# A change to a kernel

A Trainium2 kernel in raw Bass. Each change is traced through the code before it is run; then its result is given, and at the end why.

## The inputs

From the reference program:

~~~python
D_MODEL = 1024
BATCH = 1
SEQ = 1024
DEPTH = 1
DEC_BATCH = 8
DEC_SEQ = 1
PAST_LEN = 1024
PAGE_SIZE = 128
A_HEADS = 4
A_DK = 128
A_DV = 128
A_WIDTH = A_HEADS * A_DK
A_CHUNK = 64
B_WIDTH = 512
B_BLOCKS = 8
B_BW = B_WIDTH // B_BLOCKS
CONV_W = 4
LRU_C = 8.0
C_HEADS = 8
C_KV_HEADS = 2
C_GROUP = C_HEADS // C_KV_HEADS
C_DH = 64
C_WIDTH = C_HEADS * C_DH
CMP_LEN = 32
CMP_STRIDE = 16
SLC_BLK = 64
SLC_TOPN = 16
WINDOW = 512
Q_BLK = 128
SLC_QBLK = 32
ROPE_THETA = 10000.0
ATT_SCALE = C_DH ** -0.5
N_BRANCH = 3
BR_WIDTH = 512
C_KV_COLS = 6 * C_KV_HEADS * C_DH
IN_SIZES = (A_WIDTH, A_WIDTH, A_WIDTH, A_WIDTH, B_WIDTH, B_WIDTH, C_WIDTH, C_KV_COLS, 3 * C_HEADS, C_WIDTH, N_BRANCH * D_MODEL)
N_IN = sum(IN_SIZES)
ALPHA = (2 * DEPTH) ** 0.25
BETA = (8 * DEPTH) ** -0.25
LN_EPS = 1e-5
NEG_INF = -1e30
FORCED_SCORE = 1e9
kernel_name = 'hybrid_hgrn2_rglru_nsa_decoder_step'
~~~

The reference program's inputs, by name, type and shape:

~~~text
x_prompt: float32 [1, 1024, 1024]
x_sample: float32 [8, 1, 1024]
c_prompt: float32 [1, 1024]
c_sample: float32 [8, 1024]
cache_nsa_kv: float32 [1, 80, 128, 4, 2, 64]
page_table: int32 [8, 8]
state_win_kv: float32 [1, 8, 512, 2, 2, 64]
state_hgrn: float32 [1, 8, 4, 128, 128]
state_rglru: float32 [1, 8, 512]
state_conv: float32 [1, 8, 3, 512]
ada_w: float32 [1, 1024, 3072]
ada_b: float32 [1, 3072]
w_in: float32 [1, 1024, 7960]
a_lb: float32 [1, 512]
a_norm_g: float32 [1, 512]
b_conv_w: float32 [1, 4, 512]
b_conv_b: float32 [1, 512]
b_gate_a_w: float32 [1, 8, 64, 64]
b_gate_a_b: float32 [1, 512]
b_gate_x_w: float32 [1, 8, 64, 64]
b_gate_x_b: float32 [1, 512]
b_lambda: float32 [1, 512]
c_cmp_pos: float32 [1, 2, 32, 64]
c_cmp_w1: float32 [1, 2, 2048, 64]
c_cmp_w2: float32 [1, 2, 64, 64]
w_branch: float32 [1, 3, 512, 1024]
w_out: float32 [1, 1024, 1024]
ln_g: float32 [1, 1024]
ln_b: float32 [1, 1024]
~~~

## The kernel

This version passes the check below. Parts that the changes do not touch are left out, as marked.

~~~python
import concourse.bass as bass
from concourse import mybir
F32 = mybir.dt.float32
F32R = mybir.dt.float32r
BF16 = mybir.dt.bfloat16
I32 = mybir.dt.int32
ALU = mybir.AluOpType
ACT = mybir.ActivationFunctionType
AX = mybir.AxisListType.X
MUL, ADD, SUB, MAX, MIN = ALU.mult, ALU.add, ALU.subtract, ALU.max, ALU.min
P = 128
D = 1024
KT = D // P
NS = 8
T = 1024
NT = T // P
TC = NS + T
CH = TC // 3
# ... lines 19 to 36 left out
O_H = 0
# ... lines 38 to 40 left out
O_W = O_RAW + 3 * 1024
O_F = O_W + 8192
# ... lines 43 to 82 left out
class Ring:
    def __init__(self, nc, ctx, name, slots):
        self.full = ctx.enter_context(nc.semaphore(name + "_full"))
        self.free = ctx.enter_context(nc.semaphore(name + "_free"))
# ... lines 87 to 93 left out
    def acquire(self, eng):
        if self.p - self.p0 >= self.pslots:
            eng.wait_ge(self.free, self.p - self.pslots + 1)
        self.p += 1
        return (self.p - self.p0 - 1) % self.pslots
    def take(self, eng):
        self.c += 1
        eng.wait_ge(self.full, self.c)
        return (self.c - self.c0 - 1) % self.cslots
class Steps:
    def __init__(self, eng, own):
        self.eng, self.own, self.n = eng, own, {}
    def fire(self, ins, sem):
        ins.then_inc(sem, 1)
        self.n[sem.name] = self.n.get(sem.name, 0) + 1
        return self.n[sem.name]
    def mark(self, sem):
        self.eng.sem_inc(sem, 1)
        self.n[sem.name] = self.n.get(sem.name, 0) + 1
    def __call__(self, ins, sem=None):
        sem = sem or self.own
        self.eng.wait_ge(sem, self.fire(ins, sem))
# ... lines 116 to 135 left out
U_CZ, U_A, U_G, U_B, U_BG, U_M = 6, 8, 16, 18, 22, 23
U_BR = [U_M + i + (i > 9) for i in range(12)]
U_OUT = [U_M + 10, U_M + 13, U_M + 14, U_M + 15]
GATES = [(n, dt) for n in MERGE for dt in range(8)]
SGATES = range(6, 24)
GCH = 3 * len(SGATES)
# ... lines 142 to 148 stand in the diff
    return plan
GP = gate_chunks()
def attention_units():
    u = []
# ... lines 153 to 166 left out
def scores_due(u):
    def ahead(w):
        return min(w + 2, len(AU) - 1) if w + 2 < len(AU) and AU[w + 2][1] < 4 else min(w + 1, len(AU) - 1)
    first = ahead(u - 1) + 1 if u else 1
    return range(first, ahead(u) + 1)
def layer_program(nc, ctx, a, o):
    def sb(name, off, shape, dt=F32, parts=P):
        n = 1
        for x in shape:
            n *= x
        size = n * (2 if dt == BF16 else 4)
        assert 4 * off + size <= 4 * END, (name, off, size)
        t = nc.alloc_sbuf_tensor_at(name, [parts] + list(shape), dt, offset=BASE + 4 * off)
        return t[tuple([slice(None)] * (len(shape) + 1))]
    def sem(name):
        return ctx.enter_context(nc.semaphore(name))
    ps = ctx.enter_context(nc.psum_tensor("ps", [P, 8, 512], F32))
    H = [sb("h_hi", O_H, [KT, TC], F32R), sb("h_lo", O_H + KT * TC, [KT, TC], F32R)]
    Hf = [x.bitcast(F32) for x in H]
    G = sb("const_g", O_G, [GN])
    ID = G[:, 0:128]
    o_ = O_G + GN
    MOD = sb("mod", o_, [24, 9]); o_ += 216
# ... lines 190 to 203 left out
    halves_before = [0]
    for u in UNITS:
        halves_before.append(halves_before[-1] + u[2])
    halves_plain = halves_before[U_CZ]
    for u in range(U_CZ + 1, len(halves_before)):
        halves_before[u] += len(SGATES)
# ... lines 210 to 213 left out
          for i in range(3)]
    VB = sb("vs_spread", O_RAW + 2048, [NS, P])
    GST = sb("gate_stage", O_RAW + 2048, [2, CH])
    WX = [[sb("wx%d_%s" % (i, x), O_F + 8256 + 4128 * i + 2048 * j, [8, 256], F32R) for j, x in enumerate(("hi", "lo"))]
# ... lines 218 to 226 stand in the diff
        if u in U_OUT:
            return (WS[0], WX[0], WS[1], WX[1])[U_OUT.index(u)]
        return WS[u % 2]
# ... lines 230 to 236 stand in the diff
    PRMR = sb("prmr", o_ + 2048, [P], parts=60)
    CSTR = sb("cstr", o_ + 2176, [W], parts=32)
    MODR = sb("mod_rows", O_F + 16384, [2 * D], parts=9)
    GROW = sb("gate_rows", O_F + 8192, [D], parts=9)
    GBI = sb("gate_bias", O_F + 8192 + 1024, [D], parts=9)
    CT = sb("ct", O_F + 20224 + 1536, [8, 9])
    HRS = sb("hrs", o_ + 2760, [8, 8])
    POSR = sb("posr", o_ + 2832, [2, HD], parts=64)
    KV = sb("kv", O_F, [NT, 768])
    KTT = sb("kt", O_F + 6144, [4, T])
    QRT = sb("qrt", O_F + 10240, [4, T])
    CC = sb("const_c", O_F + 14336, [1792])
    QT = sb("qt", O_F + 16128, [4, T])
    o_ = O_F + 20224
# ... lines 251 to 257 left out
    CGT = sb("cgt", O_F + 5 * 768, [TC], parts=24)
# ... lines 259 to 266 left out
    o_ = O_F
# ... lines 268 to 271 left out
    KST = sb("kst", o_, [T]); o_ += 1024
# ... lines 273 to 275 left out
    assert o_ <= O_F + 16128
    o_ = O_F + 20224
# ... lines 278 to 322 left out
    SGA = sb("sga", o_, [TC]); o_ += TC
# ... lines 324 to 327 left out
    CA = sb("const_a", O_F + 1152 + 5280, [2176])
    STS = sb("sts", O_CS, [NS, P])
    OT = sb("ot", O_CS + 1024, [TC])
    ATT = sb("att", O_CS + 2056, [2, P])
    YH = [sb("y_hi", O_F, [4, TC], F32R), sb("y_lo", O_F + 4 * TC, [4, TC], F32R)]
    o_ = O_F + 8 * TC
    BXP = sb("bxp", o_, [2, 8 + 3 + T]); o_ += 2 * 1040
    BZ = sb("bz", o_, [2, TC]); o_ += 2 * TC
    BU = sb("bu", o_, [2, TC]); o_ += 2 * TC
    BR = sb("br", o_, [TC]); o_ += TC
    BI = sb("bi", o_, [TC]); o_ += TC
    BA = sb("ba", o_, [TC]); o_ += TC
    BT = sb("bt", o_, [TC]); o_ += TC
    BHS = sb("bhs", o_, [TC]); o_ += TC
# ... lines 342 to 345 left out
    YC = [sb("yc_hi", O_H, [4, TC], F32R), sb("yc_lo", O_H + 4 * TC, [4, TC], F32R)]
    ACC = sb("acc", O_F + 8 * TC, [8, TC])
    o_ = O_F + 16 * TC
    TMM = sb("tmm", o_, [CH]); o_ += CH
    YST = sb("yst", o_, [TC * 2]); o_ += 2 * TC
    SGM = [sb("sgm%d" % i, O_CS + TC * i if i < 2 else o_ + TC * (i - 2), [TC]) for i in range(4)]
    o_ += 2 * TC
# ... lines 353 to 355 left out
    XRL = sb("xrl", O_F, [3, D])
    RR = sb("rr", O_F + 3072, [2, D])
    YY = sb("yy", O_F + 5120, [2, D])
    LNG = sb("lng", O_F + 7168, [D])
    LNB = sb("lnb", O_F + 16 * TC, [D])
    BST = sb("bst", O_F + 16 * TC + 1024, [2, 6])
    BAG = sb("bag", O_F + 16 * TC + 1040, [4])
    scratch = [nc.dram_tensor("y_spill%d" % n, [P, 4, TC], F32, kind="Internal").ap() for n in range(2)]
    vs_rows = nc.dram_tensor("vs_rows", [4, NS * P], F32, kind="Internal").ap()
    gate_dram = nc.dram_tensor("gate_spill", [len(GATES), P, TC], F32, kind="Internal").ap()
# ... lines 366 to 372 stand in the diff
    gw_in = [sem("gw_in%d" % i) for i in range(2)]
    pg_in = [sem("pg_in%d" % i) for i in range(2)]
    pgc_in = [sem("pgc_in%d" % i) for i in range(2)]
    sg_in, sg_before = pg_in + pgc_in, [12 * 16 * NS // 2] * 2 + [16 * 16 * NS // 2] * 2
    outs = sem("outs")
    gate_full, gate_free = sem("gate_full"), sem("gate_free")
    gate_out = [sem("gate_out%d" % i) for i in range(2)]
    spilled = sem("spilled")
    half_split = sem("half_split")
    w_used = sem("w_used")
    own = {n: sem("own_" + n) for n in ("act", "dve", "pool")}
    kv_out = []
    def ring(name, slots):
        return Ring(nc, ctx, name, slots)
    ev = {}
    def e(name):
        if name not in ev:
# ... lines 390 to 397 stand in the diff
    ta = ring("ta", 1)
    tv = ring("tv", 1)
    sa = ring("sa", 1)
    sv, base = tr, {}
    pz = ring("pz", 4)
    tz = tq
    pq = ring("pq", 2)
    pf = ring("pf", 2)
    y_sent = [sem("y_sent%d" % i) for i in range(2)]
# ... lines 407 to 413 left out
    def yc_transposes(pe, t):
        pe.wait_ge(e("yc_tok"), t)
        b = tz.acquire(pe)
        for i in range(4):
            last = nc.tensor.transpose(ps[:, 4 + b, P * i:P * i + P], YTK[:, (t - 1) % 2, P * i:P * i + P], ID)
        last.then_inc(tz.full, 1)
    def yc_out(act, st, t):
        q = tz.take(act)
# ... lines 422 to 431 left out
    out_order = [(0, 0), (1, 0), (0, 1), (1, 1)] + [(t, half) for t in range(2, 9) for half in range(2)]
    block = ctx.enter_context(nc.Block())
    @block.sync
    def _(sp):
# ... lines 436 to 439 left out
        for k, src in ((0, a["c_sample"]), (8, a["c_prompt"])):
            sp.dma_start(C9[k:k + src.shape[0], :], src).then_inc(ld["g"], 16)
        sp.dma_start(G, const_g).then_inc(ld["g"], 16)
        r = 0
        for n in ("ada_b", "a_norm_g", "b_conv_w", "b_conv_b", "b_gate_a_b", "b_gate_x_b", "b_lambda"):
            src = a[n]
            src = (src[0] if len(src.shape) == 2 else src[0].rearrange("w c -> (w c)")).rearrange("(j p) -> j p", p=P)
            sp.dma_start(PRMR[r:r + src.shape[0], :], src).then_inc(ld["g"], 16)
            r += src.shape[0]
        sp.dma_start(CSTR[0:24, :], a["state_conv"][0].rearrange("b w c -> (b w) c")).then_inc(ld["g"], 16)
        sp.dma_start(CSTR[24:32, :], a["state_rglru"][0]).then_inc(ld["g"], 16)
        for h in range(2):
            sp.dma_start(POSR[:, h, :], a["c_cmp_pos"][0].rearrange("c j d -> (c j) d")).then_inc(ld["g"], 16)
# ... lines 453 to 466 stand in the diff
            n = half[0]
            half[0] += 1
            if n >= 3:
                sp.wait_ge(half_split, n - 2 if n < raw_two else n - 1)
            c = 0
            for col, w in runs:
                if name.startswith("br"):
                    src = a["w_branch"][0, int(name[2])].rearrange("(k p) n -> p k n", p=P)[:, :, col:col + w]
                elif name == "out":
                    src = a["w_out"][0].rearrange("(k p) n -> p k n", p=P)[:, 4 * hf:4 * hf + 4, col:col + w]
                else:
                    src = win.rearrange("(k p) n -> p k n", p=P)[:, 4 * hf:4 * hf + 4, col:col + w]
                sp.dma_start(RAW[:, raw_slot(n), :, c:c + w], src).then_inc(raw_in[raw_slot(n)], 16)
                c += w
# ... lines 481 to 492 stand in the diff
            load_unit(u)
        sp.wait_ge(e("gate_row"), 1)
        sp.dma_start(gate_rows, GROW).then_inc(adw_in[0], 16)
        for u in range(4, 6):
            load_unit(u)
        def load_w1(c, sem_):
            for h in range(2):
                hp = slice(64 * h, 64 * h + 64)
# ... lines 501 to 511 left out
        load_w1(1, ld["w1"])
        sp.wait_ge(e("w1_zero"), 3)
        for h in range(2):
            hp = slice(64 * h, 64 * h + 64)
            for c in range(2):
                sp.dma_start(W2B[hp, c, hp], a["c_cmp_w2"][0, c]).then_inc(ld["w1"], 16)
        sp.dma_start(KP[0:1, :], a["page_table"].rearrange("b (o n) -> o (b n)", o=1)).then_inc(ld["cc"], 16)
# ... lines 519 to 524 left out
        def load_gate_weights(f):
            n, dt = GATES[SGATES[f]]
# ... lines 527 to 534 left out
        def load_more_gate_weights(upto):
            while gl[0] < min(upto, len(SGATES)):
                load_gate_weights(gl[0])
                gl[0] += 1
        sp.wait_ge(e("s4_start"), 1)
        sp.wait_ge(ld["cc"], 32)
# ... lines 541 to 543 left out
        for b in range(NS):
# ... lines 545 to 549 left out
            for j in range(8):
                rows = page(j)
                hp = slice(64 * (j % 2), 64 * (j % 2) + 64)
                for par in range(2):
                    dst = PGC[hp, b % 2, j // 2, :].rearrange("q (x par d) -> q par x d", x=4, par=2)[:, par]
                    src = rows.rearrange("o (q par) c -> q par (o c)", par=2)[:, par, 0:256].rearrange("q (x d) -> q x d", x=4)
                    sp.dma_start(dst, src).then_inc(pgc_in[b % 2], 16)
            if b == 0:
                for c in range(2):
# ... lines 559 to 565 stand in the diff
                sp.dma_start(PG[:, b % 2, j, :], page(j).rearrange("o p c -> p (o c)")[:, 256:512]).then_inc(pg_in[b % 2], 16)
            wv = swin[b].rearrange("(t p) c -> p t c", p=P)
            sp.dma_start(WR[1:P, b % 2, 0, :], wv[1:P, 0, :]).then_inc(pg_in[b % 2], 16)
            sp.dma_start(WR[:, b % 2, 1:4, :], wv[:, 1:4, :]).then_inc(pg_in[b % 2], 16)
            sp.dma_start(WR[0:1, b % 2, 0, :], CS[b:b + 1, 1024:1280]).then_inc(pg_in[b % 2], 16)
            sp.dma_start(NVR[:, b % 2, :], CS[b:b + 1, 896:1024]).then_inc(pg_in[b % 2], 16)
# ... lines 572 to 579 stand in the diff
            out_dma(win_s[b, 0:511, :], swin[b, 1:512, :])
        load_unit(U_A)
        load_half(U_A + 1, 0)
        sp.wait_ge(e("yc_done"), 1)
        sp.dma_start(scratch[0], YF).then_inc(spilled, 16)
        sp.dma_start(CA, const_a).then_inc(ld["cc"], 16)
        load_half(U_A + 1, 1)
        def head_out(h):
# ... lines 588 to 594 left out
            if h < 3:
                sp.dma_start(STS, a["state_hgrn"][0, :, h + 1].rearrange("b k v -> k b v")).then_inc(ld["sts"], 16)
        sp.dma_start(STS, a["state_hgrn"][0, :, 0].rearrange("b k v -> k b v")).then_inc(ld["sts"], 16)
        for h in range(1, 4):
            load_unit(U_A + 2 * h)
            load_half(U_A + 2 * h + 1, 0)
            if h >= 2:
                head_out(h - 2)
            load_half(U_A + 2 * h + 1, 1)
        load_unit(U_G)
        head_out(2)
        load_unit(U_G + 1)
        load_unit(U_B)
        load_half(U_B + 1, 0)
        sp.wait_ge(gate_out[1], 16 * (GCH // 2) + 64)
        head_out(3)
        load_half(U_B + 1, 1)
        for j in range(4):
            if j >= 2:
                load_unit(U_B + j)
# ... lines 615 to 617 left out
            for x, n in enumerate(("b_gate_a_w", "b_gate_x_w")):
                for q in range(2):
                    hp = slice(64 * q, 64 * q + 64)
# ... lines 621 to 636 left out
        def y_in(m, hf):
# ... lines 638 to 640 left out
            sp.dma_start(YST, scratch[m - 1][:, 2 * hf:2 * hf + 2].rearrange("p c t -> p (c t)")).then_inc(ld["x"], 16)
# ... lines 642 to 657 left out
        sp.wait_ge(adw_in[0], 80)
        sp.dma_start(GB, gate_rows[8:9].to_broadcast([P, D])).then_inc(ld["g"], 16)
        sp.dma_start(GSR, gate_rows).then_inc(ld["g"], 16)
        sp.wait_ge(e("y_used"), 3)
        for t in (LNG, a["ln_g"]), (LNB, a["ln_b"]):
            sp.dma_start(t[0], t[1][0:1].to_broadcast([P, D])).then_inc(ld["g"], 16)
        load_half(U_OUT[3], 0)
        load_half(U_OUT[3], 1)
        for t in range(9):
            if t >= 3:
                sp.wait_ge(e("x_used"), t - 2)
            if t:
                sp.dma_start(XRL[:, t % 3], xv[:, t - 1]).then_inc(adw_in[t % 3], 16)
            else:
                sp.dma_start(XRL[0:8, 0], a["x_sample"].rearrange("b t d -> (b t) d")).then_inc(adw_in[0], 16)
# ... lines 673 to 680 left out
    def _(pool):
        st = Steps(pool, own["pool"])
# ... lines 683 to 735 left out
        pool.wait_ge(gate_full, GCH - 3)
        split_unit(U_CZ)
        pool.wait_ge(gate_full, GCH)
# ... lines 739 to 765 left out
        def sample_states(h):
# ... lines 767 to 769 left out
            pool.wait_ge(ld["sts"], 16 * (h + 1))
            st(nc.gpsimd.tensor_tensor(STS, STS, decay.unsqueeze(2).to_broadcast([P, NS, P]), MUL))
            pool.wait_ge(vb_in, vs_before + 16 * (h + 1))
# ... lines 773 to 802 left out
    def _(pe):
        mm = nc.tensor.matmul
        def split_product(out, wt, ht, ks, wcols, hcols, w_is_lhs):
            last = None
            n = len(ks)
            for i, k in enumerate(ks):
                for j, (x, y) in enumerate(((0, 0), (0, 1), (1, 0))):
                    wa, ha = wt[x][:, k, wcols], ht[y][:, k, hcols]
                    l, r = (wa, ha) if w_is_lhs else (ha, wa)
                    last = mm(out, lhsT=l, rhs=r, start=(i == 0 and j == 0), stop=(i == n - 1 and j == 2))
            return last
        def weights(u):
            pe.wait_ge(half_split, halves_before[u + 1])
        def drain(*rings):
            for r in rings:
                if r.p:
                    pe.wait_ge(r.free, r.p)
        pe.wait_ge(ld["g"], (2 + 1 + 7 + 2 + 2) * 16)
        nc.tensor.transpose(ps[:, 7, 0:60], PRMR, ID[0:60, 0:60])
        for j in range(4):
            nc.tensor.transpose(ps[:, 7, 64 + 32 * j:96 + 32 * j], CSTR[:, P * j:P * j + P], ID[0:32, 0:32])
        for k in range(8):
            last = nc.tensor.transpose(ps[:, 7, 192 + 9 * k:201 + 9 * k], C9[:, P * k:P * k + P], ID[0:9, 0:9])
        last = nc.tensor.transpose(ps[:, 7, 448:512], POSR.rearrange("p h d -> p (h d)"), ID[0:64, 0:64])
        last.then_inc(e("cols_psum"), 1)
        pe.wait_ge(e("ct_ready"), 1)
        def modulation(i):
            pe.wait_ge(adw_in[i % 4], 16 * (i // 4 + 1))
            if i >= 2:
                pe.wait_ge(e("mod_row"), i - 1)
            for k in range(8):
                last = mm(ps[0:9, 4 + i % 2, 0:256], lhsT=CT[:, k, :], rhs=ADW[:, i % 4, k, :], start=(k == 0), stop=(k == 7))
            last.then_inc(e("ada_used"), 1)
        def modulation_columns(i):
            pe.wait_ge(e("mod_row"), i + 1)
            for j in (2 * i, 2 * i + 1):
                last = nc.tensor.transpose(ps[:, 6, 9 * j:9 * j + 9], MODR[:, P * j:P * j + P], ID[0:9, 0:9])
            last.then_inc(e("cols_psum"), 1)
        for i in range(8):
            modulation(i)
# ... lines 843 to 861 stand in the diff
        def transpose_q(t):
            pe.wait_ge(e("q_tok"), t)
            b = tq.acquire(pe)
            for i in range(4):
                last = nc.tensor.transpose(ps[:, 4 + b, P * i:P * i + P], QTOK[:, P * i:P * i + P], ID)
            last.then_inc(tq.full, 1)
            pe.wait_ge(e("q_roped"), t)
            b = tr.acquire(pe)
            for i in range(4):
                last = nc.tensor.transpose(ps[:, 6 + b, P * i:P * i + P], QRTOK[:, P * i:P * i + P], ID)
# ... lines 872 to 887 stand in the diff
                b = tq.acquire(pe)
                for i in range(2):
                    last = nc.tensor.transpose(ps[:, 4 + b, P * i:P * i + P], KV[:, t - 1, P * i:P * i + P], ID)
                last.then_inc(tq.full, 1)
            else:
                c = 256 if u == 4 else 512
                pe.wait_ge(e("k_roped"), 8 * (u - 4) + t)
                b = tr.acquire(pe)
                nc.tensor.transpose(ps[:, 6 + b, 0:P], KV[:, t - 1, c:c + P], ID).then_inc(tr.full, 1)
        for j in range(2):
            b = p1.acquire(pe)
            for x in range(2):
                pe.wait_ge(adw_in[2 * j + x], 48)
                for k in range(8):
                    last = mm(ps[0:9, b, 256 * x:256 * x + 256], lhsT=CT[:, k, :], rhs=ADG[:, 2 * j + x, k, :], start=(k == 0), stop=(k == 7))
            last.then_inc(p1.full, 1)
        weights(2)
        for c in range(3):
            b = p1.acquire(pe)
            last = split_product(ps[:, b, 0:CH], wslot(2), H, range(8), slice(0, P), slice(CH * c, CH * c + CH), True)
# ... lines 908 to 913 stand in the diff
            c0, n = (0, NS) if t == 0 else (NS + P * (t - 1), P)
            last = nc.tensor.transpose(ps[0:n, b, 24 * t:24 * t + 24], CGT[:, c0:c0 + n], ID[0:24, 0:24])
        last.then_inc(p1.full, 1)
        for u in range(3, 6):
            weights(u)
            for t in range(9):
                b = p1.acquire(pe)
                last = split_product(ps[:, b, 0:256], wslot(u), H, range(8), slice(0, 256), tok_cols(t), False)
                last.then_inc(p1.full, 1)
                if t >= 2:
                    transpose_k(u, t - 1)
            pe.wait_ge(p1.full, p1.p)
            pe.sem_inc(w_used, 1)
            transpose_k(u, 8)
        drain(p1, tq, tr)
        for c in range(2):
            if c:
                pe.wait_ge(ld["w1"], (2 + 4) * 16)
# ... lines 932 to 968 left out
        def transposes(u):
            k, t, hh, g, k0, n = AU[u]
            pe.wait_ge(e("p_exp"), u + 1)
            for c in range(0, n, 4):
# ... lines 973 to 977 left out
                last.then_inc(rg.full, 1)
# ... lines 979 to 1011 left out
        def gates(b, i):
            for n in GP.get((b, i), ()):
# ... lines 1014 to 1016 left out
                if n:
                    pe.wait_ge(gate_free, n)
                split_product(ps[:, 1, 0:CH], WG[f % 3], H, range(8), slice(0, P), slice(CH * c, CH * c + CH), True).then_inc(gate_full, 1)
# ... lines 1020 to 1025 left out
        nc.tensor.transpose(ps[:, 2, 128:136], CS[:, 768:896], ID[0:8, 0:8]).then_inc(e("q_cols"), 1)
        pe.wait_ge(e("q_bd"), 1)
        def page_transposes(b, groups):
# ... lines 1029 to 1034 left out
            for i in groups:
# ... lines 1036 to 1040 left out
                last.then_inc(rg.full, 1)
# ... lines 1042 to 1056 left out
        pe.wait_ge(ld["w1"], (2 + 4 + 6) * 16)
# ... lines 1058 to 1060 left out
        for b in range(NS):
# ... lines 1062 to 1074 left out
            for g in range(2):
                gc = slice(64 * g, 64 * g + NCMP)
# ... lines 1077 to 1098 left out
            nc.tensor.transpose(ps[0:NCMP, 7, 404:412], PCS[:, 1:1 + NCMP], ID[0:8, 0:8])
            for i in range(8):
                nc.tensor.transpose(ps[:, 7, 412 + 8 * i:420 + 8 * i], SRW[:, P * i:P * i + P], ID[0:8, 0:8])
            nc.tensor.transpose(ps[0:1, 7, 476:484], SRW[:, 1024:1025], ID[0:8, 0:8])
            for i in range(3):
                nc.tensor.transpose(ps[:, 7, 484 + 8 * i:492 + 8 * i], PW8[:, P * i:P * i + P], ID[0:8, 0:8])
            nc.tensor.transpose(ps[:, 6, 0:8], PW8[:, 384:512], ID[0:8, 0:8]).then_inc(e("s_pt"), 1)
# ... lines 1106 to 1111 left out
            for i in range(4):
                last = mm(ps[:, 6, 24:32], lhsT=WR[:, s, i, P:2 * P], rhs=PTS[:, 80 + 8 * i:88 + 8 * i], start=(i == 0), stop=(i == 3))
            last.then_inc(e("s_pv"), 1)
            gates(b, 9)
        pe.wait_ge(e("s_ots"), NS)
        tz.restart_filling(2)
        base["tz"] = tz.p
        weights(U_CZ + 1)
        for t in range(9):
            b = pz.acquire(pe)
            for half in range(2):
                last = split_product(ps[:, b, 256 * half:256 * half + 256], wslot(U_CZ + half), H, range(8),
                                     slice(0, 256), tok_cols(t), False)
            last.then_inc(pz.full, 1)
            if t >= 2:
                yc_transposes(pe, t - 1)
        pe.wait_ge(pz.full, 9)
        pe.sem_inc(w_used, 2)
        yc_transposes(pe, 8)
        pe.wait_ge(e("cs_cz"), 1)
        mm(ps[0:64, 6, 0:512], lhsT=G[0:8, GE8:GE8 + 64], rhs=CS[:, 1304:1816], start=True, stop=True)
        mm(ps[0:64, 7, 0:24], lhsT=G[0:8, GE8:GE8 + 64], rhs=CS[:, 1280:1304], start=True, stop=True)
        for i in range(3):
            last = nc.tensor.transpose(ps[0:64, 7, 32 + P * i:32 + P * i + P], OTS[:, i, :], ID)
# ... lines 1136 to 1141 left out
        drain(pz, tz)
        def feature_group(rg, bank0, wt, wcols):
            for c in range(3):
                b = rg.acquire(pe)
                last = split_product(ps[:, bank0 + b, 0:CH], wt, H, range(8), wcols, slice(CH * c, CH * c + CH), True)
                last.then_inc(rg.full, 1)
        def a_group(h, i):
            u = U_A + 2 * h + i // 6
            if i % 6 == 0:
                weights(u)
            if i < 3 or (i >= 6 and h % 2):
                b, rg = pq.acquire(pe), pq
                last = split_product(ps[:, b, 0:CH], wslot(u), H, range(8), slice(P, 2 * P) if i >= 9 else slice(0, P),
                                     slice(CH * (i % 3), CH * (i % 3) + CH), True)
            elif i < 6:
                b, rg = pf.acquire(pe), pf
                last = split_product(ps[:, 3 + b, 0:CH], wslot(u), H, range(8), slice(P, 2 * P),
                                     slice(CH * (i % 3), CH * (i % 3) + CH), True)
            else:
                b, rg = pf.acquire(pe), pf
                for x, t in enumerate([0] if i == 6 else [2 * i - 13, 2 * i - 12]):
                    last = split_product(ps[:, 3 + b, 256 * x:256 * x + 256], wslot(u), H, range(8), slice(0, 256), tok_cols(t), False)
            last.then_inc(rg.full, 1)
            if i == 5 or i == 11 - (h + 1) % 2:
                pe.wait_ge(rg.full, rg.p)
                pe.sem_inc(w_used, 1)
        def a_gate(i):
            u = U_G + i // 6
            if i % 6 == 0:
                weights(u)
            b = pf.acquire(pe)
            x, c = i % 6 // 3, i % 3
            split_product(ps[:, 3 + b, 0:CH], wslot(u), H, range(8), slice(P * x, P * x + P),
                          slice(CH * c, CH * c + CH), True).then_inc(pf.full, 1)
            if i % 6 == 5:
                pe.wait_ge(pf.full, pf.p)
                pe.sem_inc(w_used, 1)
        natt = [0]
        def a_levels(h, c):
# ... lines 1181 to 1186 left out
            cc = slice(P * (c % 2), P * (c % 2) + P)
# ... lines 1188 to 1191 left out
            mm(ps[:, 6, 384:512], lhsT=XQ[:, q % 2, 9, cc], rhs=S["q"][:, tc], start=True, stop=True).then_inc(e("att_full"), 1)
# ... lines 1193 to 1195 left out
            nc.tensor.transpose(ps[:, 2, 0:P], XQ[:, q % 2, 8, cc], ID).then_inc(e("kot_full"), 1)
        def a_output(h, c):
# ... lines 1198 to 1200 left out
            cc = slice(P * (c % 2), P * (c % 2) + P)
# ... lines 1202 to 1218 left out
        def a_norm(h):
            for c in range(3):
# ... lines 1221 to 1223 left out
                mm(ps[:, 3 + b, 0:CH], lhsT=ONES, rhs=SGA[:, CH * c:CH * c + CH], start=True, stop=True).then_inc(pf.full, 1)
# ... lines 1225 to 1245 left out
        drain(pq, pf)
# ... lines 1247 to 1250 left out
        def columns_out(j):
            pe.wait_ge(e("oc_cols"), j + 1)
            nc.tensor.transpose(ps[0:20, 6, P * j:P * j + P], OCO[:, j % 2, 0:20], ID).then_inc(e("oc_rows"), 1)
        for j in range(5):
# ... lines 1255 to 1257 left out
            if j:
                pe.wait_ge(gw_in[(j - 1) % 2], 64 * ((j + 1) // 2))
                pe.wait_ge(e("u_ready"), j)
                for x in range(2):
                    for c in range(3):
# ... lines 1263 to 1265 left out
                        last.then_inc(ta.full, 1)
            if j < 4:
                feature_group(act3, 0, wslot(U_B + j), slice(P, 2 * P))
            else:
                weights(U_BG)
                for x in range(2):
                    feature_group(act3, 0, wslot(U_BG), slice(P * x, P * x + P))
                    base["sg%d" % x] = act3.p
            pe.wait_ge(act3.full, act3.p)
# ... lines 1275 to 1277 left out
        drain(act3, ta)
        tv.restart_filling(8)
        for m in range(3):
            for dp in range(4):
                u = U_BR[4 * m + dp]
                yt = YC if m == 1 else YH
                weights(u)
# ... lines 1285 to 1288 left out
                for x in range(2):
                    for c in range(3):
                        b = tv.acquire(pe)
                        last = split_product(ps[:, b, 0:CH], wslot(u), yt, range(4), slice(P * x, P * x + P),
                                             slice(CH * c, CH * c + CH), True)
                        last.then_inc(tv.full, 1)
                pe.wait_ge(tv.full, tv.p)
# ... lines 1296 to 1298 left out
        drain(tv)
        tv.restart_filling(4)
        pe.wait_ge(e("acc_low"), 8)
        for t, half in out_order:
            b = tv.acquire(pe)
            for q in (2 * half, 2 * half + 1):
                if t == 0:
                    weights(U_OUT[q])
                last = split_product(ps[:, b, 256 * (q % 2):256 * (q % 2) + 256], wslot(U_OUT[q]), H, range(8), slice(0, 256), tok_cols(t), False)
            last.then_inc(tv.full, 1)
    @block.scalar
    def _(act):
        st = Steps(act, own["act"])
        A = nc.scalar.activation
        CP = ACT.Copy
        act.wait_ge(e("ct_ready"), 1)
        st(A(LN[:, 16:20], PRM[:, 56:60], ACT.Abs))
# ... lines 1316 to 1334 stand in the diff
                src = ps[:, b, :].rearrange("p (g h d) -> p g h d", g=2, h=4)
                dst = QTOK.rearrange("p (h g d) -> p g h d", g=2, h=4)
                st(A(dst, src, CP), e("q_tok"))
                st.mark(p1.free)
# ... lines 1339 to 1356 stand in the diff
        for u in range(3, 6):
            c = (u - 3) * 256
            for t in range(9):
                b = p1.take(act)
                if t == 0:
                    st(A(CS[:, 512 + c:768 + c], ps[0:8, b, 0:256], CP), p1.free)
                else:
                    st(A(KV[:, t - 1, c:c + 256], ps[:, b, 0:256], CP), e("kv_tok"))
                    st.mark(p1.free)
# ... lines 1366 to 1370 left out
        for c in range(2):
            act.wait_ge(e("hid"), c + 1)
            for h in range(2):
                hp = slice(64 * h, 64 * h + 64)
                ins = A(HKV[hp, c, 64 * h:64 * h + NCMP], ps[hp, 1 + c, 0:NCMP], ACT.Gelu_apprx_tanh, bias=PB[hp, c:c + 1])
                st(ins, e("hid_gelu") if h else None)
        def exps(u):
# ... lines 1378 to 1381 left out
            if k == 0:
                st(A(PR[:, u % 3, 0:512], SC, ACT.Exp, scale=SCALE), e("p_exp"))
            else:
                s = score_banks(u)[0]
                src = ps[:, s:s + 2, :].rearrange("p b c -> p (b c)")[:, 0:P * n]
                st(A(PR[:, u % 3, 0:P * n], src, ACT.Exp, bias=NM[:, u % 4:u % 4 + 1], scale=SCALE,
                     accum_out=SM[:, t % 2, 8 * k + 2 * hh + g:8 * k + 2 * hh + g + 1]), e("p_exp"))
        def ta_out(u):
            n = min(4, AU[u][5])
            ta.take(act)
            if u >= 2:
                act.wait_ge(e("pv_done"), u - 1)
            st(A(PT[:, u % 2, 0:P * n], ps[:, 4, 0:P * n], CP), ta.free)
# ... lines 1395 to 1408 left out
        def gates(b, i):
            for n in GP.get((b, i), ()):
                f, c, s = n // 3, n % 3, n % 2
                act.wait_ge(gate_full, n + 1)
                if n >= 2:
                    act.wait_ge(gate_out[s], 16 * (n // 2))
                st(A(GST[:, s], ps[:, 1, 0:CH], ACT.Tanh, scale=0.5), gate_free)
                act.dma_start(gate_dram[SGATES[f]][:, CH * c:CH * c + CH], GST[:, s]).then_inc(gate_out[s], 16)
# ... lines 1417 to 1461 left out
        for t in range(9):
            act.wait_ge(pz.full, t + 1)
# ... lines 1464 to 1476 left out
        def a_group(h, i):
            S = AS[h % 2]
            c = i % 3
            cc = slice(CH * c, CH * c + CH)
            if i < 3 or (i >= 6 and h % 2):
                n = a_product(h, i)
                act.wait_ge(pq.full, n + 1)
# ... lines 1484 to 1499 left out
            else:
                b = pf.take(act)
                if i == 6:
                    for hh in range(2):
                        vs = AV[(h + hh) % 3]["vs"]
                        st(A(vs, ps[0:8, 3 + b, P * hh:P * hh + P], CP), pf.free if hh else None)
                        act.dma_start(vs_rows[h + hh].rearrange("(b v) -> b v", b=NS), vs).then_inc(vs_out, 16)
# ... lines 1507 to 1510 left out
        def a_gate(i):
# ... lines 1512 to 1517 left out
            if c == 2:
                act.dma_start(gate_dram[2 + i // 3], dst).then_inc(gate_out[1], 16)
# ... lines 1520 to 1551 left out
        def a_sample(h):
            if h:
                act.wait_ge(e("sts_done"), h)
            else:
                act.wait_ge(half_split, raw_two)
                for i in range(2):
                    act.wait_ge(gate_out[i], 16 * (GCH // 2))
            act.wait_ge(vs_out, vs_before + 32 * (h // 2 + 1))
            act.dma_start(VB.rearrange("p b v -> p (b v)"), vs_rows[h:h + 1].to_broadcast([P, NS * P])).then_inc(vb_in, 16)
# ... lines 1561 to 1580 left out
        for j in range(5):
# ... lines 1582 to 1612 left out
            if j < 4:
                for c in range(3):
                    b = act3.take(act)
                    st(A(BZ[:, j % 2, CH * c:CH * c + CH], ps[:, b, 0:CH], CP), act3.free)
            if j:
                act.wait_ge(e("b_om"), jj + 1)
                st(A(BT, BT, ACT.Sqrt, scale=2.0))
# ... lines 1620 to 1623 left out
        for d in range(8):
            act.wait_ge(e("sg_used"), 16 + d + 1)
            st(A(H[0][:, d], ACC[:, d], CP, scale=0.5), e("acc_high"))
        for t in range(9):
            act.wait_ge(e("var_ready"), t + 1)
            st(A(LN[:, 8 + t % 2:9 + t % 2], BAG[:, 1:2], ACT.Sqrt, bias=G[:, GEPS:GEPS + 1]), e("sd_ready"))
    @block.vector
    def _(v):
        st = Steps(v, own["dve"])
        V = nc.vector
        tt, ts, stt, cp = V.tensor_tensor, V.tensor_scalar, V.scalar_tensor_tensor, V.tensor_copy
# ... lines 1635 to 1647 left out
        for i in range(8):
            v.wait_ge(e("ada_used"), i + 1)
            st(cp(MODR[:, 256 * i:256 * i + 256], ps[0:9, 4 + i % 2, 0:256]), e("mod_row"))
        v.wait_ge(e("cols_psum"), 9)
        st(tt(MOD[:, 0:16, :], ps[:, 6, 0:144].rearrange("p (j c) -> p j c", c=9), bc(PRM[:, 0:16].unsqueeze(2), [P, 16, 9]), ADD))
        st(V.tensor_scalar_add(MOD[:, 8:16, :], MOD[:, 8:16, :], 1.0), e("mod_ready"))
        v.wait_ge(e("cols_psum"), 10)
        st(tt(HRS, ps[:, 7, 320:384].rearrange("p (d b) -> p d b", d=8), MOD[:, 8:16, 0:8], MUL))
# ... lines 1656 to 1666 stand in the diff
            ta_ = RTA[0:parts, 0:64 * n].rearrange("p (h d) -> p h d", d=HD)
            tb_ = RTB[0:parts, 0:64 * n].rearrange("p (h d) -> p h d", d=HD)
            tab = tab.unsqueeze(1)
            st(tt(ta_, x, bc(tab[:, :, 0:64], [parts, n, 64]), MUL))
# ... lines 1671 to 1673 left out
        def qr_out(t):
            q = tr.take(v)
            st(cp(QRT[:, :, P * (t - 1):P * t], ps[:, 6 + q, :].rearrange("p (h c) -> p h c", h=4)), tr.free)
        v.wait_ge(ld["cc"], 16)
        for t in range(1, 9):
            v.wait_ge(e("q_tok"), t)
            if t >= 2:
                v.wait_ge(tr.full, t - 1)
# ... lines 1682 to 1688 left out
        v.wait_ge(adw_in[0], 64)
        st(tt(GROW, GROW, GBI, ADD), e("gate_row"))
        v.wait_ge(adw_in[0], 80)
        for u in (4, 5):
            c = 256 * (u - 3)
            def kr_out(t):
                q = tr.take(v)
# ... lines 1696 to 1707 left out
        st.mark(e("kv_done"))
        for c in range(2):
            if c:
                v.wait_ge(ld["w1"], (2 + 4) * 16)
# ... lines 1712 to 1868 left out
        for t in range(1, 9):
            v.wait_ge(e("z_sig"), t)
            if t >= 3:
                v.wait_ge(tz.full, base["tz"] + t - 2)
# ... lines 1873 to 1897 left out
        v.wait_ge(ld["cc"], 48)
# ... lines 1899 to 1902 left out
        def a_group(h, i):
            S = AS[h % 2]
            c = i % 3
            cc = slice(CH * c, CH * c + CH)
# ... lines 1907 to 1920 left out
        def a_factors(h, q):
# ... lines 1922 to 1924 left out
            for i in range(8):
# ... lines 1926 to 1932 left out
                xv = x.rearrange("p (n two m) -> p n two m", two=2, m=m)[:, :, 1, :]
# ... lines 1934 to 1989 left out
        def b_conv(j):
# ... lines 1991 to 1996 left out
            for i in (1, 2, 3):
                st(stt(up, in0=xp[:, i:i + T], scalar=cw[i], in1=up, op0=MUL, op1=ADD))
# ... lines 1999 to 2005 left out
        def b_recurrence(j):
# ... lines 2007 to 2014 left out
            st(V.tensor_tensor_scan(BHS[:, NS:TC], BA[:, NS:TC], BI[:, NS:TC], 0.0, MUL, ADD))
# ... lines 2016 to 2018 left out
            st(tt(YH[1][:, j], BA, YH[0][:, j].bitcast(F32), SUB))
            oc = OCO[:, s]
            st(cp(oc[:, 0:8], BXP[:, s, 0:8]))
            st(cp(oc[:, 8:11], BXP[:, s, 8 + T:11 + T]))
            st(cp(oc[:, 11:12], BHS[:, TC - 1:TC]))
# ... lines 2024 to 2026 left out
            st.mark(e("oc_cols"))
            st.mark(e("b_done"))
# ... lines 2029 to 2034 left out
        st.mark(e("oc_done"))
        st.mark(e("y_split"))
        tv.restart_emptying(8)
        n = 0
        def y_split(m, hf):
            if m == 1:
                v.wait_ge(w_used, U_M)
            else:
                v.wait_ge(e("y_used"), 1)
            dst = YC if m == 1 else YH
            v.wait_ge(ld["x"], 9 * 16 + 16 * (2 * (m - 1) + hf + 1))
            for i in range(2):
                src = YST[:, TC * i:TC * i + TC]
                st(cp(dst[0][:, 2 * hf + i], src))
                st(tt(dst[1][:, 2 * hf + i], src, dst[0][:, 2 * hf + i].bitcast(F32), SUB))
            st.mark(e("yst_used"))
            if hf:
                st.mark(e("y_split"))
        def acc_low(d):
            v.wait_ge(e("acc_high"), d + 1)
            st(stt(H[1][:, d], in0=ACC[:, d], scalar=0.5, in1=Hf[0][:, d], op0=MUL, op1=SUB), e("acc_low"))
        for m in range(3):
            for dt in range(8):
                if m < 2 and dt in (2, 5):
                    y_split(m + 1, dt // 5)
                if n < 2:
                    v.wait_ge(act3.free, base["sg%d" % n])
                else:
                    v.wait_ge(sg_in[n % 4], sg_before[n % 4] + 16 * (n // 4 + n % 4 // 2))
                for c in range(3):
                    b = tv.take(v)
                    cc = slice(CH * c, CH * c + CH)
                    dst = ACC[:, dt, cc] if m == 0 else TMM
                    st(stt(dst, in0=SGM[n % 4][:, cc], scalar=1.0, in1=ps[:, b, 0:CH], op0=ADD, op1=MUL), tv.free)
                    if m:
                        st(tt(ACC[:, dt, cc], ACC[:, dt, cc], TMM, ADD))
                st.mark(e("sg_used"))
# ... lines 2072 to 2075 left out
        v.wait_ge(ld["g"], 14 * 16 + 64)
        tv.restart_emptying(4)
        v.wait_ge(e("y_used"), 3)
        def gated(t, half):
            r = P if t else NS
            gate = GB if t else GSR[0:8]
            b = tv.take(v)
            hc = slice(512 * half, 512 * half + 512)
            st(tt(RR[0:r, t % 2][:, hc], gate[:, hc], ps[0:r, b, :], MUL), tv.free)
        for t, half in out_order[:3]:
            gated(t, half)
        for t in range(9):
# ... lines 2088 to 2094 left out
            v.wait_ge(adw_in[t % 3], (80 if t % 3 == 0 else 48) + 16 * (t // 3 + 1))
# ... lines 2096 to 2136 left out
~~~

## The check

Each version is built for the chip and then run in the instruction-level simulator with its race detector on. The run must end, and the outputs must be finite and agree with the reference within bounds. A version can fail by a data race, a semaphore race, a deadlock, NaN or inf, wrong values, a read of memory that it has not written, or a refusal by the build. The simulator fills memory that was never written with NaN and refuses most reads of bytes that still belong to an earlier tile. The race detector takes semaphore waits and drains, with what follows from them, as order. Queue order serves between TensorE's matmuls and transposes, except in the row-tile case below; on another engine it does not order a compute instruction's write after an earlier compute instruction's read, whatever the distance. It also counts as data races, when nothing orders them, two engines on one PSUM bank and 32-partition quadrant, reads included; two matmuls from different row tiles of one tiling mode into one bank and quadrant; and two Pool instructions in which different Q7 cores both read or both write the same 16 partitions, the cores being counted from each operand's start partition. A wait on an engine's compute instruction covers its earlier compute instructions. Most reads of SBUF or PSUM bytes last written under another tensor's name are refused, padding included.

## Change 1, to the kernel above

~~~diff
--- before.py
+++ after.py
@@ -142,7 +142,7 @@
 def gate_chunks():
     plan, n = {}, 0
     for key, count in ([(("start", 0), 2), (("start", 1), 2)]
-                       + [((b, i), 1) for b in range(NS) for i in ((2, 3, 4, 6, 7, 8) if b < NS - 1 else range(1, 9))]):
+                       + [((b, i), 1) for b in range(NS) for i in ((2, 3, 4, 6, 7) if b == NS - 1 else (1, 2, 3, 4, 6, 7, 8) if b % 2 else (2, 3, 4, 6, 7, 8))]):
         plan[key] = range(n, n + count)
         n += count
     assert n == GCH
@@ -218,9 +218,9 @@
           for i in range(2)]
     WB = [[sb("wb%d_%s" % (i, x), O_W + 4096 + 2048 * i + 1024 * j, [4, 256], F32R) for j, x in enumerate(("hi", "lo"))]
           for i in range(2)]
-    raw_two = halves_before[U_A]
+    raw_two = halves_before[U_CZ] + len(SGATES)
     def raw_slot(n):
-        return n % 3 if n < raw_two else (n - raw_two + 1) % 2
+        return n % 3 if n < raw_two else (n - raw_two) % 2
     def wslot(u):
         if u in U_BR:
             return WB[U_BR.index(u) % 2]
@@ -230,7 +230,7 @@
     XIN = sb("xin", O_F, [NT, D])
     ADW = sb("adw", O_F + 8192, [4, 8, 256])
     ADG = sb("adg", O_F, [4, 8, 256])
-    HRAW = sb("hraw", O_F + 16384, [2, T])
+    HRAW = sb("hraw", O_F + 16384, [4, 512])
     o_ = O_F + 18432
     XS = sb("xs", o_, [D], parts=NS)
     C9 = sb("c9", o_ + 1024, [D], parts=9)
@@ -366,7 +366,7 @@
     gate_rows = nc.dram_tensor("gate_rows_dram", [9, D], F32, kind="Internal").ap()
     win = a["w_in"][0]
     const_g, const_c, const_a = a["const_g"], a["const_c"], a["const_a"]
-    ld = {n: sem("ld_" + n) for n in ("g", "x", "cc", "w1", "sts")}
+    ld = {n: sem("ld_" + n) for n in ("g", "x", "x2", "cc", "w1", "sts")}
     adw_in = [sem("adw_in%d" % i) for i in range(4)]
     w1_first, w1_before = adw_in[3], 48
     raw_in = [sem("raw_in%d" % i) for i in range(3)]
@@ -390,8 +390,8 @@
             ev[name] = sem(name)
         return ev[name]
     act3 = ring("xt", 4)
-    hraw_ring = ring("hraw", 2)
-    vs_out, vb_in, vs_before = hraw_ring.full, hraw_ring.free, 8
+    hraw_ring = ring("hraw", 4)
+    vs_out, vb_in, vs_before = hraw_ring.full, hraw_ring.free, 16
     p1 = ring("p1", 4)
     tq = ring("tq", 2)
     tr = ring("tr", 2)
@@ -453,14 +453,6 @@
         sp.dma_start(XS, a["x_sample"].rearrange("b t d -> (b t) d")).then_inc(ld["x"], 16)
         adv = a["ada_w"][0].rearrange("(k p) n -> p k n", p=P)
         xv = a["x_prompt"][0].rearrange("(t p) d -> p t d", p=P)
-        for i in range(8):
-            if i >= 4:
-                sp.wait_ge(e("ada_used"), i - 3)
-            sp.dma_start(ADW[:, i % 4], adv[:, :, 256 * i:256 * i + 256]).then_inc(adw_in[i % 4], 16)
-            if i < 4:
-                sp.dma_start(XIN[:, i], xv[:, i]).then_inc(ld["x"], 16)
-        for i in range(4, 8):
-            sp.dma_start(XIN[:, i], xv[:, i]).then_inc(ld["x"], 16)
         half = [0]
         def load_half(u, hf):
             name, runs, nh = UNITS[u]
@@ -481,12 +473,21 @@
         def load_unit(u):
             for hf in range(UNITS[u][2]):
                 load_half(u, hf)
-        load_unit(0)
-        load_unit(1)
+        for i in range(8):
+            if i >= 4:
+                sp.wait_ge(e("ada_used"), i - 3)
+            sp.dma_start(ADW[:, i % 4], adv[:, :, 256 * i:256 * i + 256]).then_inc(adw_in[i % 4], 16)
+            if i < 4:
+                sp.dma_start(XIN[:, i], xv[:, i]).then_inc(ld["x"], 16)
+            elif i < 7:
+                load_half((i - 4) // 2, (i - 4) % 2)
+        for i in range(4, 8):
+            sp.dma_start(XIN[:, i], xv[:, i]).then_inc(ld["x2"], 16)
+        load_half(1, 1)
         sp.wait_ge(act3.full, 16)
         for i in range(4):
             sp.dma_start(ADG[:, i], adv[:, :, 2 * D + 256 * i:2 * D + 256 * i + 256]).then_inc(adw_in[i], 16)
-        sp.wait_ge(e("h_ready"), 1)
+        sp.wait_ge(e("h_ready"), 2)
         sp.dma_start(GBI, a["ada_b"][0:1, 2 * D:3 * D].to_broadcast([9, D])).then_inc(adw_in[0], 16)
         sp.dma_start(CC, const_c).then_inc(ld["cc"], 16)
         for u in range(2, 4):
@@ -559,7 +560,7 @@
                     for x in range(2):
                         sp.dma_start(W1S[:, c, :, x, :], a["c_cmp_w1"][0, c, 1024 * x:1024 * x + 1024].rearrange("(j p) o -> p j o", p=P)).then_inc(ld["w1"], 16)
                     sp.dma_start(W2S[:, c], a["c_cmp_w2"][0, c]).then_inc(ld["w1"], 16)
-            load_more_gate_weights(2 * b + 3)
+            load_more_gate_weights(2 * b + 3 + (b >= 3))
             if b >= 2:
                 sp.wait_ge(e("s_pv"), b - 1)
             for j in range(8):
@@ -572,8 +573,6 @@
         load_more_gate_weights(len(SGATES))
         sp.wait_ge(half_split, halves_plain + len(SGATES))
         half[0] += len(SGATES)
-        for i in range(2):
-            sp.wait_ge(gate_out[i], 16 * (GCH // 2))
         for u in range(U_CZ, U_A):
             load_unit(u)
         for b in range(NS):
@@ -843,19 +842,22 @@
             if i:
                 modulation_columns(i - 1)
         modulation_columns(7)
-        pe.wait_ge(ld["x"], 9 * 16)
+        pe.wait_ge(ld["x"], 5 * 16)
         for d in range(8):
             dc = slice(P * d, P * d + P)
             last = nc.tensor.transpose(ps[:, 7, 320 + 8 * d:328 + 8 * d], XS[:, dc], ID[0:8, 0:8])
         last.then_inc(e("cols_psum"), 1)
+        def x_columns(hf, d):
+            b = act3.acquire(pe) + 4 * hf
+            for t in range(4):
+                last = nc.tensor.transpose(ps[:, b, P * t:P * t + P], XIN[:, 4 * hf + t, P * d:P * d + P], ID)
+            last.then_inc(act3.full, 1)
         for d in range(8):
-            dc = slice(P * d, P * d + P)
-            for hf in range(2):
-                b = act3.acquire(pe)
-                for t in range(4):
-                    last = nc.tensor.transpose(ps[:, b, P * t:P * t + P], XIN[:, 4 * hf + t, dc], ID)
-                last.then_inc(act3.full, 1)
-        drain(act3)
+            x_columns(0, d)
+        pe.wait_ge(ld["x2"], 4 * 16)
+        pe.wait_ge(hraw_ring.free, 1)
+        for d in range(4):
+            x_columns(1, d)
         pe.wait_ge(e("h_ready"), 1)
         def tok_cols(t):
             return slice(0, P) if t == 0 else slice(NS + P * (t - 1), NS + P * t)
@@ -872,16 +874,22 @@
             last.then_inc(tr.full, 1)
         weights(1)
         for t in range(9):
+            if t == 2:
+                drain(act3)
+            if t == 5:
+                pe.wait_ge(e("h_ready"), 2)
             b = p1.acquire(pe)
             for half in range(2):
                 last = split_product(ps[:, b, 256 * half:256 * half + 256], wslot(half), H, range(8),
                                      slice(0, 256), tok_cols(t), False)
             last.then_inc(p1.full, 1)
+            if t < 2:
+                x_columns(1, 4 + 2 * t)
+                x_columns(1, 5 + 2 * t)
             if t >= 2:
                 transpose_q(t - 1)
         pe.wait_ge(p1.full, 9)
         pe.sem_inc(w_used, 2)
-        transpose_q(8)
         def transpose_k(u, t):
             if u == 3:
                 pe.wait_ge(e("kv_tok"), t)
@@ -908,6 +916,7 @@
             last.then_inc(p1.full, 1)
         pe.wait_ge(p1.full, p1.p)
         pe.sem_inc(w_used, 1)
+        transpose_q(8)
         pe.wait_ge(p1.free, p1.p)
         b = p1.acquire(pe)
         for t in range(9):
@@ -1316,19 +1325,21 @@
         st(A(LN[:, 16:20], LN[:, 16:20], ACT.Exp, scale=-1.0))
         st(A(LN[:, 16:20], LN[:, 16:20], ACT.Ln, bias=1.0), e("lam_ln"))
         act.wait_ge(e("mod_ready"), 1)
-        for d in range(8):
+        def h_rows(hf, d):
             s = hraw_ring.acquire(act)
-            for hf in range(2):
-                b = act3.take(act)
-                st(A(HRAW[:, s, 512 * hf:512 * hf + 512], ps[:, b, :], ACT.Identity, bias=MOD[:, d, 8:9], scale=MOD[:, 8 + d, 8:9]), act3.free)
+            b = act3.take(act) + 4 * hf
+            st(A(HRAW[:, s], ps[:, b, :], ACT.Identity, bias=MOD[:, d, 8:9], scale=MOD[:, 8 + d, 8:9]), act3.free)
             st.mark(hraw_ring.full)
+        for hf in range(2):
+            for d in range(8):
+                h_rows(hf, d)
         for t in range(9):
             b = p1.take(act)
             if t == 0:
                 st(A(CS[:, 0:512], ps[0:8, b, :], CP), p1.free)
             else:
                 if t == 1:
-                    act.wait_ge(e("h_ready"), 1)
+                    act.wait_ge(e("h_ready"), 2)
                 if t >= 2:
                     act.wait_ge(e("q_roped"), t - 1)
                     act.wait_ge(tq.full, t - 1)
@@ -1339,18 +1350,17 @@
             if t >= 2:
                 q = tq.take(act)
                 st(A(QT[:, :, P * (t - 2):P * (t - 1)], ps[:, 4 + q, :].rearrange("p (h c) -> p h c", h=4), CP), tq.free)
-        q = tq.take(act)
-        st(A(QT[:, :, P * 7:P * 8], ps[:, 4 + q, :].rearrange("p (h c) -> p h c", h=4), CP), tq.free)
         def k_out(t):
             q = tq.take(act)
             st(A(KTT[:, 0:2, P * (t - 1):P * t], ps[:, 4 + q, 0:256].rearrange("p (h c) -> p h c", h=2), CP), tq.free)
-        act.wait_ge(e("h_ready"), 1)
         for j in range(2):
             b = p1.take(act)
             st(A(GROW[:, 512 * j:512 * j + 512], ps[0:9, b, :], CP), p1.free)
         for c in range(3):
             b = p1.take(act)
             st(A(CGT[:, CH * c:CH * c + CH], ps[0:24, b, 0:CH], CP), p1.free)
+        q = tq.take(act)
+        st(A(QT[:, :, P * 7:P * 8], ps[:, 4 + q, :].rearrange("p (h c) -> p h c", h=4), CP), tq.free)
         b = p1.take(act)
         st(A(CS[:, 1280:1304], ps[0:8, b, 0:24], CP))
         st(A(G3, ps[:, b, 24:216].rearrange("p (t c) -> p t c", t=8), ACT.Sigmoid), p1.free)
@@ -1656,11 +1666,13 @@
         st(tt(HRS, HRS, MOD[:, 0:8, 0:8], ADD))
         st(cp(H[0][:, :, 0:8], HRS))
         st(tt(H[1][:, :, 0:8], HRS, Hf[0][:, :, 0:8], SUB))
-        for d in range(8):
-            s = hraw_ring.take(v)
-            st(cp(H[0][:, d, NS:TC], HRAW[:, s, :]))
-            st(tt(H[1][:, d, NS:TC], HRAW[:, s, :], Hf[0][:, d, NS:TC], SUB), hraw_ring.free)
-        st.mark(e("h_ready"))
+        for hf in range(2):
+            hc = slice(NS + 512 * hf, NS + 512 * hf + 512)
+            for d in range(8):
+                s = hraw_ring.take(v)
+                st(cp(H[0][:, d, hc], HRAW[:, s]))
+                st(tt(H[1][:, d, hc], HRAW[:, s], Hf[0][:, d, hc], SUB), hraw_ring.free)
+            st.mark(e("h_ready"))
         def rope(dst, src, tab, n, sem_, parts=P):
             x = src.rearrange("p (h d) -> p h d", d=HD)
             y = dst.rearrange("p (h d) -> p h d", d=HD)
~~~

### Trace

1. Hunks in order.
   - `gate_chunks`: the chunk plan per (sample, position).
   - `raw_two`, `raw_slot`: RAW goes to two slots earlier, with other parity.
   - `HRAW`: [2, T] becomes [4, 512].
   - `ld`: new semaphore "x2".
   - `hraw_ring`: 4 slots, `vs_before` 16.
   - SP: ADW, XIN and weight loads interleaved; XIN tiles 4 to 7 now increment `ld["x2"]`; `h_ready` wait becomes 2.
   - `load_more_gate_weights(2 * b + 3 + (b >= 3))`.
   - SP: `gate_out` waits before U_CZ removed.
   - PE: x transposes by half in banks 0-3 and 4-7; first wait is `ld["x"]` 80, then `ld["x2"]` 64.
   - PE: the second half is finished inside the q loop; `transpose_q(8)` moves behind unit 2.
   - ACT: `h_rows`, `h_ready` 2, and the last QT copy moves.
   - DVE: H written by halves, `h_ready` marked twice.

2. Chunk count: GCH = 3*18 = 54. The start keys give 4; b = 0, 2, 4, 6 give 6 each = 24; b = 1, 3, 5 give 7 each = 21; b = 7 gives 5. The sum is 54, so the assert holds. Positions 1 to 8 were all in the old plan for b = 7, and `gates(b, 9)` still finds nothing.

3. Can the extra gate weight at b >= 3 stall SP? With WG of three slots, f reuses the slot of f-3, so it needs 3*(f-2) chunks. At b = 3 the last f is 9, needing 21; samples 0 to 2 supply 4+6+7+6 = 23. At b = 4, f = 11 needs 27 of 30; at b = 7, f = 17 needs 45 of 49. All lie inside earlier samples. The body of `load_gate_weights` and the Pool splits are left out; the printed arithmetic alone does not exclude a cycle.

4. RAW. `raw_two` is now halves_plain + 18, the index of the first U_CZ half. That half takes slot 0, the next slot 1, and so on. The wait `n - 1` covers the previous user n-2 of the same slot. Before the first, SP waits `half_split >= halves_plain + len(SGATES)`. GST and VB start at O_RAW + 2048, which is slot 2; U_CZ no longer touches slot 2, so the removed `gate_out` waits are not needed for that overlap. `a_sample(0)` still waits for both `gate_out` semaphores before writing VB. This closes.

5. First x half. `act3` has 4 slots, so `x_columns(0, d)` uses banks 0-3 for d = 0..7. It needs XS and XIN 0 to 3: 5 DMAs, 80 on `ld["x"]`. SP now sends exactly XS plus i = 0..3 there, so every one of those has landed. `x2` gets 4*16 = 64, as awaited.

6. Second half, banks 4-7. Do these collide with DVE reads of banks 4-7 (MODR, MOD, HRS)? PE waits `hraw_ring.free` 1, which DVE raises after those reads in its stream, each fenced by its own `st` wait. At t = 0 and 1 of the q loop, p1 uses banks 0 and 1; `h_ready` 1 says that ACT's reads of the first half are over, as DVE took all eight rows. `transpose_q(1)` at t = 2 uses banks 4 and 6 after `drain(act3)`, at 16 frees. No bank is shared unordered.

7. H columns: t = 4 ends at 8 + 512 = 520, the end of the first half. t = 5 starts at 520 and waits `h_ready` 2. Does ACT block? It takes all 16 rows before p1; PE fills p1 twice with four slots free, issues rows 12 to 15, then drains. HRAW slots recycle through DVE. This ends without a cycle.

8. Aliases. QT starts at O_F + 16128 and HRAW at O_F + 16384; ACT waits `h_ready` 2 at t == 1, before its first QT write. ADG over XIN is loaded after `act3.full` 16, so after all transposes. The ring totals are 16 full and 16 free, equal to `vs_before`, so the later `vs_out` and `vb_in` waits still start from the right base.

9. `transpose_q(8)`: tq order at PE is q 1..8 then k; ACT takes q 8 after the three CGT copies and before `k_out`. PE issues it after the three unit-2 products, then waits for `p1.free`, which ACT reaches without needing q 8. No cycle.

10. Who else counts on `ld["x"]`? Tiles 4 to 7 moved four increments, 64, off it, so the base after the start is 5*16 = 80 where it was 144. Later increments come from `y_in`: `sp.dma_start(YST, scratch[m - 1]...).then_inc(ld["x"], 16)`. DVE's `y_split` is unchanged: `v.wait_ge(ld["x"], 9 * 16 + 16 * (2 * (m - 1) + hf + 1))`. For m = 1, hf = 0 this asks for 160.

11. Can 160 be reached? Each of m = 1, 2 and hf = 0, 1 has one YST load: four loads, at most 80 + 64 = 144. Could a left-out line add the missing 64? In the passing code XS plus eight XIN tiles made exactly the 144 that PE awaited. A further increment before YST would have let the old 160 pass before YST landed. The constant thus counted only those nine, and no hunk adds an increment. Moreover, YST is a single buffer and `yst_used` is marked after the wait, so later loads probably stay behind it as well.

12. Consequence: in the merge, at m = 0, dt = 2, DVE calls `y_split(1, 0)` and stops at 160 for ever. `tv.free` no longer rises, so PE stops on its tv slots. `y_split`, `acc_high` and the outputs never follow. The Trainium skill's hang page names an unsatisfiable semaphore wait as a usual cause of a hang.

13. Ranking: the printed lines of the start, the gate plan and the RAW change close without a race. The wait in `y_split` cannot be met on any schedule, as its constant still counts the four increments moved to `x2`. The forecast is a hang in the merge stage.

Verdict before the run: it deadlocks (chance of passing: 4 in 100).

### Result

The version failed with a data race.

~~~text
PsumBankConflict: PSUM bank conflict (core 0): PE WRITE(ps) and the earlier Activation READ(ps) both use PSUM bank 1, partitions 0-31, and nothing orders them: the earlier instruction is Activation instruction #549 and engine PE is only synchronized with Activation instructions through #547.
Prior Instruction I-17469 : ACT Activation wait:S[gate_out1]>=416 out=[dt.float32@gate_stage_78_set+344:[[688, 128], [1, 344]]] in=[dt.float32@ps_set+512:[[4096, 128], [1, 344]], 0, 0.5, 0] func=ActivationFunctionType.Tanh  update:S[gate_free]++1
Current Instruction I-10081 :  PE Matmult out=[dt.float32@ps_set+512:[[4096, 128], [1, 256]]] in=[dt.float32r@w0_hi_67_set:[[2048, 128], [1, 256]], dt.float32r@h_hi_49_set+8:[[8256, 128], [1, 128]]] start_tensor_calc=True stop_tensor_calc=False tile_size=(128, 128) tile_position=(0, 0) 
~~~

## Trying a fix

The message pairs the prior ACT instruction #549, a Tanh reading bank 1 and updating `gate_free`, with a later PE matmul into bank 1. The Tanh's wait for 416 = 16*26 on `gate_out1` marks n = 53, the last chunk. The matmul's stationary operand starts at `h_hi` column 8, and its moving operand at `w0_hi`: t = 1 of the U_CZ loop. PE waits `gate_free` n before chunk n, at most 53, so nothing printed covers the 54th read; PE reaches only #547. Formerly SP's two waits for `gate_out` at 16*27 preceded the U_CZ loads, so `weights` carried that order. The RAW hunk deleted them. A repair needs PE to wait for all GCH frees before the pz loop; restoring SP's waits would undo the earlier loads. Separately, steps 10 to 12 hold: `y_split` still counts nine early increments on `ld["x"]` where five remain, so it asks for 160 of 144.

~~~diff
--- before.py
+++ after.py
@@ -1124,4 +1124,5 @@
             gates(b, 9)
         pe.wait_ge(e("s_ots"), NS)
+        pe.wait_ge(gate_free, GCH)
         tz.restart_filling(2)
         base["tz"] = tz.p
@@ -2055,5 +2056,5 @@
                 v.wait_ge(e("y_used"), 1)
             dst = YC if m == 1 else YH
-            v.wait_ge(ld["x"], 9 * 16 + 16 * (2 * (m - 1) + hf + 1))
+            v.wait_ge(ld["x"], 5 * 16 + 16 * (2 * (m - 1) + hf + 1))
             for i in range(2):
                 src = YST[:, TC * i:TC * i + TC]
~~~

`gate_free` reaches exactly 54, and the last Tanh waits only for its chunk and an older spill, so PE's wait ends and orders bank 1 without holding back SP's loads. `y_split` then asks for 96 to 144, one step per YST load. The remaining risk is another order that the deleted `gate_out` waits supplied, above all for reads of `gate_dram` in left-out lines; `a_sample(0)` waits for both semaphores and likely carries it. A pass is more likely than not. Chance of passing: 80 in 100.

The patched version passed the check.

The pass confirms both mends together: the bank conflict is gone and `y_split` ends. No run tested either alone, and the patched version was not run on a chip. It cures the faults and keeps the earlier loads; PE's token 0, in bank 0, now also waits for the last Tanh. "The RAW hunk deleted them" is false: the `gate_out` waits went in the SP hunk before the U_CZ loads. That `a_sample(0)` carries the `gate_dram` order remains a guess at left-out lines.

## Why change 1 failed

The deciding rule is the check's: two engines on one PSUM bank and quadrant need order, reads included. Before the change the order ran from the two `gate_out` semaphores through SP's loads and the split to `half_split`, which `weights(U_CZ + 1)` awaits. The remaining `pool.wait_ge(gate_full, GCH)` orders PE's product, not ACT's read. The Trainium skill's PSUM page says such an overlap raises `PSUM_COLLISION` and mostly gives wrong data, so a chip is harmed when the two coincide. For `y_split`, a wait must ask for a count that its increments can reach.

The trace in hindsight. Step 4 went wrong. It took the removed `gate_out` waits as guarding GST and VB in RAW; "not needed for that overlap" is true of that overlap alone, but it concluded "This closes" without asking what else followed from them on other engines. The first four `pz.acquire` calls have no wait, so setting bank 1 beside `ps[:, 1, 0:CH]` in ACT's `gates` shows the open read.

Steps 10 to 12 found a second fault from the printed counts. The first run stopped at the race before it; the patched version, with both mends, passed, which agrees with that finding though no run showed the hang. Step 13 ranked the hang first, although the race is met before the merge, and its claim that nothing there races is false for the `gate_out` waits, which it counted with the RAW change; no run reported a race in the start or the gate plan.

To carry over. When a change deletes a wait on a loading queue, follow what it ordered on through the later semaphores to the other engines. Check in particular whether the next ring to reuse a PSUM bank awaits the last reader under the bank's earlier use.
